# A change to a kernel

A Trainium2 kernel in Tile for eight cores. Each change is traced through the code before it is run; then its result is given, and at the end why.

## The inputs

From the reference program:

~~~python
D_MODEL = 2048
BATCH = 1
SEQ = 256
DEPTH = 1
N_MEM = 256
EPS = 1e-5
D_MIX = D_MODEL
D_A = D_MIX // 2
D_B = D_MIX - D_A
CHUNK = 128
A_GROUPS = 8
A_GROUP_DIM = D_A // A_GROUPS
HEAD_DIM = 64
B_Q_HEADS = D_B // HEAD_DIM
B_KV_HEADS = 2
B_GROUP = B_Q_HEADS // B_KV_HEADS
WINDOW = 128
BLOCK = 128
X_HEADS = 4
X_HEAD_DIM = D_MODEL // X_HEADS
D_FF = 5632
IN_COLS = 2 * D_A + D_B + 2 * B_KV_HEADS * HEAD_DIM
NEG = -1e30
kernel_name = "hybrid_sgu_swa_sink_macaron_layer"
_drawn_inputs = setup_float32
def setup_float32(seed: int = 0) -> dict:
    key = jax.random.key(0)
    ks = jax.random.split(key, 32)
    L, D, F = DEPTH, D_MODEL, D_FF
    def nrm(k, shape, scale):
        return jax.random.normal(k, shape, dtype=jnp.float32) * scale
    def gain(k, shape):
        return 1.0 + 0.05 * jax.random.normal(k, shape, dtype=jnp.float32)
    return {
        "x": nrm(ks[0], (BATCH, SEQ, D), 1.0),
        "mem": nrm(ks[1], (BATCH, N_MEM, D), 1.0),
        "g_ffn1": gain(ks[2], (L, D)),
        "w1_gate": nrm(ks[3], (L, D, F), D ** -0.5),
        "w1_up": nrm(ks[4], (L, D, F), D ** -0.5),
        "w1_down": nrm(ks[5], (L, F, D), F ** -0.5),
        "g_mix": gain(ks[6], (L, D)),
        "w_in": nrm(ks[7], (L, D, IN_COLS), D ** -0.5),
        "g_v": gain(ks[8], (L, D_A)),
        "w_s": nrm(ks[9], (L, A_GROUPS, CHUNK, CHUNK), 0.5 * CHUNK ** -0.5),
        "b_s": 1.0 + 0.1 * jax.random.normal(ks[10], (L, A_GROUPS, CHUNK), dtype=jnp.float32),
        "sinks": nrm(ks[11], (L, B_Q_HEADS), 0.5),
        "g_a_out": gain(ks[12], (L, D_A)),
        "g_b_out": gain(ks[13], (L, D_B)),
        "w_out": nrm(ks[14], (L, D_MIX, D), D_MIX ** -0.5),
        "g_x": gain(ks[15], (L, D)),
        "g_mem": gain(ks[16], (L, D)),
        "w_xq": nrm(ks[17], (L, D, D), D ** -0.5),
        "w_xkv": nrm(ks[18], (L, D, 2 * D), D ** -0.5),
        "w_xo": nrm(ks[19], (L, D, D), D ** -0.5),
        "g_ffn2": gain(ks[20], (L, D)),
        "w2_gate": nrm(ks[21], (L, D, F), D ** -0.5),
        "w2_up": nrm(ks[22], (L, D, F), D ** -0.5),
        "w2_down": nrm(ks[23], (L, F, D), F ** -0.5),
        "g_final": gain(ks[24], (D,)),
    }
def setup_float32(seed=0):
    import zlib
    import numpy as np
    out = dict(_drawn_inputs(seed))
    spreads = {}
    factors = {'g_v': 7.448, 'sinks': 4.316, 'g_x': 8.0, 'g_mem': 8.0, 'g_ffn2': 3.952}
    for name, (base, spread) in spreads.items():
        noise = np.random.default_rng([zlib.crc32(name.encode()), seed]).standard_normal(out[name].shape)
        drawn = base * np.exp(spread * noise) if base else spread * noise
        out[name] = __import__('jax').numpy.asarray(drawn.astype(out[name].dtype))
    for name, factor in factors.items():
        out[name] = (out[name] * factor).astype(out[name].dtype)
    return out
def setup_inputs():
    return {k: jnp.asarray(v).astype(jnp.bfloat16) for k, v in setup_float32(0).items()}
~~~

## The kernel

This version passes the check below. Parts that the changes do not touch are left out, as marked.

~~~python
import ml_dtypes
import numpy as np
import concourse.tile as tile
import concourse.bass as bass
from concourse import mybir
from concourse.masks import make_identity
BF = mybir.dt.bfloat16
FP = mybir.dt.float16
F32 = mybir.dt.float32
C8 = ("core_a", "core_b", "hbm")
C4 = ("core_a", "core_b")
AF = mybir.ActivationFunctionType
# ... lines 13 to 34 left out
class K:
    def __init__(self, tc, ins, outs):
        self.tc, self.nc, self.ins, self.out = tc, tc.nc, ins, outs[0]
    def ps(self, shape, dt=F32, name="bank"):
        return self.pp.tile(shape, dt, tag="b", name=name)
    def wload(self, out, in_):
        d = self.nc.sync.dma_start(out=out, in_=in_)
        q = self.wq
        if len(q) >= self.depth:
            self.tc.add_manual_dep(
                d.ins, q[-self.depth].ins.name,
                mybir.DependencyInfo(mybir.DependencyClass.Sync, mybir.DependencyReason.DATA),
                reason="queue depth")
        q.append(d)
        if self.gate is not None:
            self.tc.add_manual_dep(
                d.ins, self.gate.ins.name,
                mybir.DependencyInfo(mybir.DependencyClass.Sync, mybir.DependencyReason.DATA),
                reason="paced load")
            self.gate = None
        return d
# ... lines 56 to 64 left out
    def diag(self, col, n, name):
        d = self.tmp.tile([128, n, 128], F32, tag="diag", name=name)
        for i in range(n):
            self.nc.vector.tensor_scalar(out=d[:, i], in0=self.identF, scalar1=col[:, i:i + 1], scalar2=None, op0=ALU.mult)
        return d
    def bcast(self, d, n, out):
        p = self.ps([128, n * 128])
        self.nc.tensor.matmul(p[:], self.onesF[:], d[:].rearrange("p a b -> p (a b)"), start=True, stop=True)
        self.nc.vector.tensor_copy(out, p[:])
    def send(self, out, in_, pat="R p f -> S p R f", rearrange=False):
        cc = self.cc
        s = cc.sems[self.nsem]
        self.nsem += 1
        kw = {"rearrange": pat} if rearrange else {"repeat": pat}
        inc = cc.remote_dma_broadcast_einops(out, in_, remote_sem=s, **kw)
        return (s, inc, out)
    def recv(self, tok):
        s, inc, out = tok
        self.cc.wait_inc(s, inc, acquire=[out])
    FT = (320, 448, 576, 0, 128, 256)
    def load_gu(self, w, gate, up):
        g = gate[0].rearrange("(k p) f -> p k f", p=128)
        u = up[0].rearrange("(k p) f -> p k f", p=128)
        ks = self.gu_groups
        for a, b in ks:
            self.wload(w[:, a:b, 1024:1408], g[:, a:b, 320:704])
            self.wload(w[:, a:b, 576:1024], u[:, a:b, 256:704])
        for a, b in ks:
            self.wload(w[:, a:b, 256:576], g[:, a:b, 0:320])
            self.wload(w[:, a:b, 0:256], u[:, a:b, 0:256])
    def gu_cols(self, j, x):
        f = self.FT[j]
# ... lines 97 to 107 stand in the diff
        nc.vector.tensor_tensor(out=t[0:rows], in0=gate, in1=rsb[0:rows], op=ALU.mult)
        s = tmp.tile([128, 256], F32, tag="gs", name="gs")
        nc.scalar.activation(s[0:rows], t[0:rows], AF.Silu)
        u = tmp.tile([128, 256], F32, tag="gup", name="gup")
        upr = rsb[128 - rows:128]
        nc.vector.tensor_tensor(out=u[0:rows], in0=up, in1=upr, op=ALU.mult)
        nc.vector.tensor_tensor(out=dst, in0=s[0:rows], in1=u[0:rows], op=ALU.mult)
    def gate_up(self, w, rhs, korder, rsb_fn, split, mid=None, done=None, order=(0, 1), late=None):
        nc = self.nc
        rsb = None
        for pos, c in enumerate(order):
            njs = (3, 2)[c]
            banks = [self.ps([128, 2, 256], name="gu") for _ in range(njs)]
            tail = self.ps([128, 256], name="gut") if c == 1 else None
            def mm(j, ki):
                k = korder[ki]
# ... lines 124 to 130 stand in the diff
            for ki in range(split):
                for j in range(njs):
                    mm(j, ki)
                if tail is not None:
                    mmt(ki)
                if pos == 0 and ki == 3 and mid is not None:
                    mid()
            if rsb is None:
                rsb = rsb_fn()
            elif late is not None:
                late()
            for j in range(njs):
                for ki in range(split, 16):
                    mm(j, ki)
                a = self.acts.tile([128, 256], FP, tag="act%d" % (3 * c + j), name="act")
                self.act_piece(banks[j][:, 0], banks[j][:, 1], 128, rsb, a[:])
                done(3 * c + j, a)
            if tail is not None:
                for ki in range(split, 16):
                    mmt(ki)
                a = self.acts.tile([64, 256], FP, tag="act5", name="act")
                self.act_piece(tail[0:64], tail[64:128], 64, rsb, a[:])
                done(5, a)
    def down_steps(self, wd, wdt, order):
        for j in order:
            for r in range(8):
                if j < 5:
                    yield j, self.actall[j][:, r], wd[:, r, j]
                else:
                    yield 5, self.actall[5][0:64, r], wdt[:, r]
    def fill(self, ns):
        while ns > 0 and self.fillers:
            try:
                ns -= next(self.fillers[0])
            except StopIteration:
                self.fillers.pop(0)
    def build(self):
        tc, nc, ins = self.tc, self.nc, self.ins
# ... lines 169 to 175 stand in the diff
        mm, V, S, P = nc.tensor.matmul, nc.vector, nc.scalar, nc.gpsimd
        W1 = big.tile([128, 16, 1408], BF, tag="gu", name="W1")
        WD1 = big.tile([128, 5, 2048], BF, tag="wd", name="WD1")
        WD1t = big.tile([64, 2048], BF, tag="wdt", name="WD1t")
        xT = big.tile([128, 16, 256], FP, tag="t8a", name="xT")
        xn = big.tile([128, 2, 2048], BF, tag="t8b", name="xn")
        win_t = big.tile([128, 16, 576], BF, tag="win", name="win_t")
        self.actall = [rb.tile([128, 8, 256], FP, name="actall%d" % j) for j in range(6)]
        H0 = [rb.tile([128, 8, 256], FP, name="H0%d" % i) for i in range(2)]
        H1 = [rb.tile([128, 8, 256], FP, name="H1%d" % i) for i in range(2)]
        ssma = rb.tile([128, 8, 2], F32, name="ssma")
        ss1a = [rb.tile([128, 8, 1], F32, name="ss1a%d" % i) for i in range(2)]
        ssva = [rb.tile([128, 8, 1], F32, name="ssva%d" % i) for i in range(2)]
        ssya = [rb.tile([128, 8, 2], F32, name="ssya%d" % i) for i in range(2)]
# ... lines 190 to 193 left out
        F, Pall = H0, H0[1][:, :, 0:256]
        Kall, Vall, parts, Mall = self.actall[2:4], self.actall[0:2], self.actall[0:2], self.actall[4:6]
        gsA = sm.tile([16, 128], BF, name="gsA")
        gsB = sm.tile([11, 128], BF, name="gsB")
        x = ins["x"][0]
        nc.gpsimd.dma_start(out=gsA[:], in_=ins["g_ffn1"].rearrange("a (k p) -> (a k) p", p=128))
        for c in range(2):
            nc.sync.dma_start(out=xn[:, 0, c * 1024:(c + 1) * 1024], in_=x[0:128, c * 1024:(c + 1) * 1024])
            nc.scalar.dma_start(out=xn[:, 1, c * 1024:(c + 1) * 1024], in_=x[128:256, c * 1024:(c + 1) * 1024])
        identF = sm.tile([128, 128], F32, name="identF")
        make_identity(nc, identF[:])
        identF = identF[:]
        self.identF = identF
        identB = sm.tile([128, 128], BF, name="identB")
# ... lines 208 to 213 stand in the diff
        P.memset(onesB[:], 1.0)
        self.nhalf = sm.tile([128, 4], F32, name="nhalf")
        P.memset(self.nhalf[:], -0.5)
        self.junk = sm.tile([128, 1], F32, name="junk")
        self.load_gu(W1, ins["w1_gate"], ins["w1_up"])
        mo = sm.tile([128, 2, 256], BF, name="mo")
        self.wload(mo[:], ins["mem"][0].rearrange("(h p) f -> p h f", p=128)[:, :, bass.ds(pid * 256, 256)])
        xo = sm.tile([128, 2, 256], BF, name="xo")
        self.wload(xo[:], x.rearrange("(h p) f -> p h f", p=128)[:, :, bass.ds(pid * 256, 256)])
        for r, n, nm in ((0, 2, "g_mem"), (2, 2, "g_mix"), (4, 2, "g_x"), (6, 2, "g_ffn2"), (8, 1, "g_v"), (9, 1, "g_a_out"), (10, 1, "g_b_out")):
            nc.gpsimd.dma_start(out=gsB[r:r + n], in_=ins[nm].rearrange("a (k p) -> (a k) p", p=128))
        wsn = sm.tile([128, 128], BF, name="wsn")
        nc.gpsimd.dma_start(out=wsn[:], in_=ins["w_s"][0, 0])
        bsb = sm.tile([128, 128], BF, name="bsb")
        nc.gpsimd.dma_start(out=bsb[:], in_=ins["b_s"][0].to_broadcast([128, 128]))
        gfb = sm.tile([128, 256], BF, name="gfb")
# ... lines 230 to 242 stand in the diff
        V.tensor_copy(gT[:, 0:16], gp[:])
        gmem, gmix, gx, gf2 = gT[:, 16:18], gT[:, 18:20], gT[:, 20:22], gT[:, 22:24]
        gv, ga, gb = gT[:, 24:25], gT[:, 25:26], gT[:, 26:27]
        def transposes(k0, on_act):
            p = self.ps([128, 4, 256], BF, name="tp")
            for kk in range(4):
                for h in range(2):
                    nc.tensor.transpose(p[:, kk, h * 128:(h + 1) * 128], xn[:, h, (k0 + kk) * 128:(k0 + kk + 1) * 128], identB[:])
            if not on_act:
                V.tensor_tensor(out=xT[:, k0:k0 + 4], in0=p[:], in1=gT[:, k0:k0 + 4].unsqueeze(2).to_broadcast([128, 4, 256]), op=ALU.mult)
            else:
                for kk in range(4):
                    S.activation(xT[:, k0 + kk], p[:, kk], AF.Copy, scale=gT[:, k0 + kk:k0 + kk + 1])
# ... lines 256 to 262 stand in the diff
        st = {}
        def mid1():
            for h in range(2):
                j1 = sm.tile([128, 2048], BF, tag="hgx", name="j1")
                S.activation(j1[:], xn[:, h], AF.Square, accum_out=ssx[:, h:h + 1])
            st["d"] = self.diag(self.rs_col(ssx[:], 2, 1.0 / 2048, "rsx"), 2, "dx")
        mp = sm.tile([128, 2, 256], FP, tag="qT", name="mp")
        def rsb1():
            self.bcast(st["d"], 2, rs1b[:])
            return rs1b
        def prep():
# ... lines 274 to 279 stand in the diff
                    nc.tensor.transpose(mop[:, j, h * 128:(h + 1) * 128], mo[:, h, j * 128:(j + 1) * 128], identB[:])
            for j in range(2):
                V.tensor_scalar(out=mp[:, j], in0=mop[:, j], scalar1=gmem[:, j:j + 1], scalar2=None, op0=ALU.mult)
            ssm = sm.tile([128, 2], F32, name="ssm")
            for h in range(2):
# ... lines 285 to 295 stand in the diff
            for g in range(2):
                V.tensor_copy(maskS[:, g, 0:256], tab[:, 0:256])
                V.tensor_scalar(out=maskS[:, g, 256:257], in0=sinkb[:, g:g + 1], scalar1=8.0, scalar2=None, op0=ALU.mult)
        with tc.collective(replica_groups=G, shared_outs=[t[:] for t in shared], sems=44) as cc:
            self.cc = cc
            acts = {}
            self.gate_up(W1, lambda k: xT[:, k], list(range(16)), rsb1, 8, mid1, acts.__setitem__, (0, 1), prep)
            self.depth = 3
            kvraw = big.tile([128, 16, 256], BF, tag="t8b", name="kvraw")
            for a in range(0, 16, 8):
                self.wload(kvraw[:, a:a + 8], win[:, a:a + 8, 3072:3328])
            for dst, i in ((128, 1), (0, 0), (320, 2)):
                for a in range(0, 16, 8):
# ... lines 309 to 351 stand in the diff
            down(0)
            V.tensor_copy(win_t[:, :, 256:320], kvraw[:, :, bass.ds((pidv // 4) * 64 + 128, 64)])
# ... lines 354 to 364 stand in the diff
            gu_ = [sm.tile([128, 128], FP, name="gu%d" % h) for h in range(2)]
            gvn = [sm.tile([128, 128], F32, name="gvn%d" % h) for h in range(2)]
            yg = [sm.tile([128, 2, 128], FP, tag="hg", bufs=4, name="yg") for _ in range(2)]
            D = [dict(), dict()]
            def win_v(h):
# ... lines 370 to 376 stand in the diff
                c = (0, 320, 448)[i]
                for k in range(16):
                    mm(D[h]["z"][:, i], win_t[:, k, c:c + 128], H0[h][:, k // 2, (k % 2) * 128:(k % 2 + 1) * 128], start=k == 0, stop=k == 15)
            def rs1(h):
                self.recv(ts1[h])
                r = D[h]["r1"] = self.rs_sum(ss1a[h], 1, 2048, "r1%d" % h)
                D[h]["d1"] = self.diag(r, 1, "d1")
            def rs1bc(h):
                r1b = D[h]["r1b"] = sm.tile([128, 128], F32, name="r1b%d" % h)
                self.bcast(D[h]["d1"], 1, r1b[:])
            def evac_v(h):
                zv, r1 = D[h]["zv"], D[h]["r1"]
                V.tensor_scalar(out=vs[h][:], in0=zv[:, 128:192], scalar1=r1[:, 0:1], scalar2=None, op0=ALU.mult)
# ... lines 390 to 401 left out
                D[h]["sp"] = [self.ps([128, 257], name="sp") for _ in range(2)]
# ... lines 403 to 409 left out
            def softmax(h):
                n = 128 * (h + 1)
                sp = D[h]["sp"]
# ... lines 413 to 420 left out
            def expn(h):
                n = 128 * (h + 1)
                sp = D[h]["sp"]
                mx, den, pr, pn = D[h]["sm"]
                for g in range(2):
                    S.activation(pr[:, g, 0:n + 1], sp[g][:, 0:n + 1], AF.Exp, scale=0.125, bias=mx[:, g:g + 1], accum_out=den[:, g:g + 1])
                V.reciprocal(den[:], den[:])
                for g in range(2):
                    V.tensor_scalar(out=pn[:, g, 0:n], in0=pr[:, g, 0:n], scalar1=den[:, g:g + 1], scalar2=None, op0=ALU.mult)
                D[h]["pn"] = pn
# ... lines 431 to 438 left out
            def av(h):
# ... lines 440 to 445 left out
                sq = D[h]["sq"] = tmp.tile([128, 2, 128], BF, tag="sqy", bufs=2, name="sqy")
                S.activation(sq[:, 1], op[:], AF.Square)
            def gate1(h):
                self.recv(D[h]["tsv"])
                rv = self.rs_sum(ssva[h], 1, 1024, "rv%d" % h)
                vn = D[h]["vn"] = tmp.tile([128, 128], FP, tag="vn", bufs=2, name="vn")
                V.tensor_scalar(out=vn[:], in0=gvn[h][:], scalar1=rv[:, 0:1], scalar2=None, op0=ALU.mult)
# ... lines 453 to 460 left out
            def ysend(h):
                D[h]["ty"] = self.send(H1[h][:], yg[h][:].rearrange("p a b -> p (a b)"))
                sq = D[h]["sq"]
                S.activation(sq[:, 0], D[h]["ya"][:], AF.Square)
            def ssy(h):
                sp = self.ps([128, 2], name="ssyp")
# ... lines 467 to 472 left out
            def kv(i):
                if i == 2:
                    for t in st["tm"][0:2]:
                        self.recv(t)
                p = self.ps([128, 256], name="kvp")
                for k in range(16):
                    mm(p[:], wxkv[:, k, i * 128:(i + 1) * 128], Mall[k % 2][:, k // 2], start=k == 0, stop=k == 15)
                    yield 131
                V.tensor_tensor(out=kvs[:, i], in0=p[:], in1=rsmb[:], op=ALU.mult)
                if i < 2:
                    tK[i] = self.send(Kall[i][:], kvs[:, i])
                else:
                    tV[i - 2] = self.send(Vall[i - 2][:], kvs[:, i])
            def vw(hd):
                if hd == 0:
                    for i in range(2):
                        self.recv(tV[i])
                p = self.ps([128, 2, 256], name="vwp")
                for mt in range(2):
                    for d in range(4):
                        r, j = 2 * hd + d // 2, d % 2
# ... lines 494 to 511 stand in the diff
            mask_mm(0)
# ... lines 513 to 523 stand in the diff
            evac_v(1)
# ... lines 525 to 543 stand in the diff
            self.fill(600)
            av(1)
            ysend(1)
# ... lines 547 to 614 stand in the diff
            for i in range(2):
                self.recv(tK[i])
                nc.sync.dma_start(out=Kown[:, :, i], in_=Kall[i][:, bass.ds((pid // 2) * 2, 2), :])
            self.recv(tq)
            Hx = H0[0]
# ... lines 620 to 630 stand in the diff
            xs = self.ps([128, 256], name="xs")
            for m in range(4):
                mm(xs[:], qT[:, m], Kown[:, m // 2, m % 2], start=m == 0, stop=m == 3)
            self.recv(ts2)
            r2 = self.rs_sum(ss2a, 1, 2048, "r2")
            sc2 = sm.tile([128, 1], F32, name="sc2")
            V.tensor_scalar(out=sc2[:], in0=r2[:], scalar1=512.0 ** -0.5, scalar2=None, op0=ALU.mult)
            mx2 = sm.tile([128, 1], F32, name="mx2")
            V.tensor_reduce(out=mx2[:], in_=xs[:], axis=AX.X, op=ALU.max)
            nb2 = sm.tile([128, 1], F32, name="nb2")
            V.tensor_scalar(out=nb2[:], in0=mx2[:], scalar1=sc2[:, 0:1], scalar2=-1.0, op0=ALU.mult, op1=ALU.mult)
            pe2 = tmp.tile([128, 256], F32, tag="sc", name="pe2")
            dn2 = sm.tile([128, 1], F32, name="dn2")
# ... lines 644 to 650 stand in the diff
                nc.tensor.transpose(pp2[:, mt], pb2[:, mt * 128:(mt + 1) * 128], identH[:])
            pT2 = sm.tile([128, 256], FP, name="pT2")
# ... lines 653 to 701 stand in the diff
            for i, (j, a, w) in enumerate(steps[:cut]):
                if i % 8 == 0:
                    self.recv(toks[j])
                for h in range(2):
                    mm(dn[:, h], a[:, h * 128:(h + 1) * 128], w, start=i == 0 and h == 0, stop=False, skip_group_check=True)
            for j in order[3:]:
                self.recv(toks[j])
            tf = []
            for h in range(2):
                for i, (j, a, w) in enumerate(steps[cut:]):
                    mm(dn[:, h], a[:, h * 128:(h + 1) * 128], w, start=False, stop=i == 23, skip_group_check=True)
                h4 = tmp.tile([128, 256], F32, tag="h4", name="h4")
                V.scalar_tensor_tensor(out=h4[:], in0=dn[:, h], scalar=0.5, in1=h3n[:, h], op0=ALU.mult, op1=ALU.add)
                pay = sm.tile([128, 256], FP, name="pay%d" % h)
                ssf = sm.tile([128, 1], F32, name="ssf%d" % h)
                V.tensor_tensor(out=pay[:], in0=h4[:], in1=gfb[:], op=ALU.mult)
                sq4 = tmp.tile([128, 256], BF, tag="sq4", name="sq4")
                S.activation(sq4[:], h4[:], AF.Square, accum_out=ssf[:])
                tf.append((self.send(F[h][:], pay[:]), self.send(ssfa[h][:], ssf[:])))
            for h in range(2):
                self.recv(tf[h][1])
                rf = self.rs_sum(ssfa[h], 1, 2048, "rf%d" % h)
                self.recv(tf[h][0])
# ... lines 725 to 747 stand in the diff
        return self.rs_col(s[:], n, 1.0 / width, name)
def kernel(tc, ins, outs):
    k = K(tc, ins, outs)
    with tc.sbuf_pool(name="big", bufs=1) as k.big, tc.sbuf_pool(name="sm", bufs=1) as k.sm, \
            tc.sbuf_pool(name="tmp", bufs=1) as k.tmp, tc.sbuf_pool(name="rb", bufs=1) as k.rb, \
            tc.psum_pool(name="pp", bufs=8) as k.pp:
        k.acts = k.sm
        with tc.manual_schedule():
            k.build()
~~~

## The check

Each version is built for the chip and then run in the instruction-level simulator with its race detector on. The run must end, and the outputs must be finite and agree with the reference within bounds. A version can fail by a data race, a semaphore race, a deadlock, NaN or inf, wrong values, a read of memory that it has not written, or a refusal by the build. The simulator fills memory that was never written with NaN and refuses most reads of bytes that still belong to an earlier tile. Tile gives a tile its slot at its first write; tiles of one tag take their slots in the order in which the code first writes them, while other ready work may be reordered; a deadlock over slots is found when the kernel is built.

## Change 1, to the kernel above

~~~diff
--- before.py
+++ after.py
@@ -97,11 +97,13 @@
         if x == 0:
             return f + 256 if f < 320 else f + 704
         return f if f < 256 else f + 320
-    def load_down(self, wd, wdt, w):
+    def load_down(self, wd, wdt, w, order):
         v = w[0].rearrange("(r f) c -> f r c", r=8)
-        for j in range(5):
-            self.wload(wd[:, :, j, :], v[self.FT[j]:self.FT[j] + 128])
-        self.wload(wdt[:], v[256:320])
+        for j in order:
+            if j < 5:
+                self.wload(wd[:, :, j, :], v[self.FT[j]:self.FT[j] + 128])
+            else:
+                self.wload(wdt[:], v[256:320])
     def act_piece(self, gate, up, rows, rsb, dst):
         nc, tmp = self.nc, self.tmp
         t = tmp.tile([128, 256], F32, tag="gt", name="gt")
@@ -124,7 +126,9 @@
                 st, sp = ki == 0, ki == 15
                 for x in range(2):
                     f = self.gu_cols(3 * c + j, x)
-                    nc.tensor.matmul(banks[j][:, x], w[:, k, f:f + 128], rhs(k), start=st and x == 0, stop=sp, skip_group_check=True)
+                    i = nc.tensor.matmul(banks[j][:, x], w[:, k, f:f + 128], rhs(k), start=st and x == 0, stop=sp, skip_group_check=True)
+                    if ki == 0 and j == 0:
+                        self.first = i
             def mmt(ki):
                 k = korder[ki]
                 nc.tensor.matmul(tail[:], w[:, k, 512:640], rhs(k), start=ki == 0, stop=ki == 15)
@@ -169,7 +173,7 @@
         pid = nc.sync.partition_id()
         pidv = nc.vector.partition_id()
         self.wq, self.depth, self.nsem = [], 6, 0
-        self.fillers, self.gate = [], None
+        self.fillers, self.gate, self.warm = [], None, 24
         self.gu_groups = [(0, 2), (2, 4), (4, 8), (8, 12), (12, 16)]
         tab_d = nc.inline_tensor(_tables(), name="ktab")
         big, sm, tmp, rb = self.big, self.sm, self.tmp, self.rb
@@ -208,6 +212,8 @@
         V.tensor_copy(identB[:], identF)
         identH = sm.tile([128, 128], FP, name="identH")
         V.tensor_copy(identH[:], identF)
+        ident2 = sm.tile([128, 128], BF, name="ident2")
+        V.tensor_scalar(out=ident2[:], in0=identF, scalar1=2.0, scalar2=None, op0=ALU.mult)
         self.onesF = sm.tile([128, 128], F32, name="onesF")
         P.memset(self.onesF[:], 1.0)
         onesB = sm.tile([128, 1], BF, name="onesB")
@@ -230,13 +236,18 @@
         nc.gpsimd.dma_start(out=gfb[:], in_=ins["g_final"][:].unsqueeze(0).to_broadcast([128, 256]))
         sinkb = sm.tile([128, 2], BF, name="sinkb")
         nc.gpsimd.dma_start(out=sinkb[:], in_=ins["sinks"][:, :].to_broadcast([128, 2]))
-        tab = sm.tile([128, 384], BF, name="tab")
+        tab = sm.tile([128, 384], BF, tag="tab", name="tab")
         nc.gpsimd.dma_start(out=tab[:], in_=tab_d[:, :])
         wdv = ins["w1_down"][0]
         for j in range(5):
             self.wload(WD1[:, j], wdv[self.FT[j]:self.FT[j] + 128])
         self.wload(WD1t[:], wdv[256:320])
         win = ins["w_in"][0].rearrange("(k p) f -> p k f", p=128)
+        zero = sm.tile([128, 128], BF, tag="rsmb", name="zero")
+        V.memset(zero[:], 0.0)
+        wu = self.ps([128, 128], name="wu")
+        for _ in range(self.warm):
+            mm(wu[:], zero[:], zero[:], start=True, stop=True)
         gT = sm.tile([128, 27], F32, name="gT")
         gp = self.ps([128, 16], BF)
         nc.tensor.transpose(gp[:], gsA[:], identB[0:16, 0:16])
@@ -256,7 +267,6 @@
         for k0 in range(0, 16, 4):
             transposes(k0, (k0 // 4) % 2 == 1)
         rs1b = sm.tile([128, 256], F32, tag="rsb", name="rs1b")
-        h0 = sm.tile([128, 2, 256], F32, tag="hA", name="h0")
         wsT = sm.tile([128, 128], FP, name="wsT")
         maskS = sm.tile([128, 2, 257], BF, name="maskS")
         ssx = sm.tile([128, 2], F32, name="ssx")
@@ -274,6 +284,7 @@
             gp2 = self.ps([128, 11], BF)
             nc.tensor.transpose(gp2[:], gsB[:], identB[0:11, 0:11])
             V.tensor_copy(gT[:, 16:27], gp2[:])
+            V.tensor_scalar(out=gT[:, 18:20], in0=gT[:, 18:20], scalar1=0.5, scalar2=None, op0=ALU.mult)
             mop = self.ps([128, 2, 256], BF)
             for j in range(2):
                 for h in range(2):
@@ -285,11 +296,6 @@
                 j2 = tmp.tile([128, 256], BF, tag="sq4", name="j2")
                 S.activation(j2[:], mo[:, h], AF.Square, accum_out=ssm[:, h:h + 1])
             st["tm"] = [self.send(Mall[j][:], mp[:, j]) for j in range(2)] + [self.send(ssma[:], ssm[:])]
-            xop = self.ps([128, 2, 256], BF)
-            for j in range(2):
-                for h in range(2):
-                    nc.tensor.transpose(xop[:, j, h * 128:(h + 1) * 128], xo[:, h, j * 128:(j + 1) * 128], identB[:])
-            S.copy(h0[:], xop[:])
             wp = self.ps([128, 128], BF)
             nc.tensor.transpose(wp[:], wsn[:], identB[:])
             V.tensor_tensor(out=wsT[:], in0=wp[:], in1=tab[:, 256:384], op=ALU.mult)
@@ -309,43 +315,58 @@
                     self.wload(win_t[:, a:a + 8, dst:dst + 128], win[:, a:a + 8, bass.ds(pid * 128 + 1024 * i, 128)])
             wxkv = W1[:, :, 640:1152]
             xkv = ins["w_xkv"][0].rearrange("(k p) f -> p k f", p=128)
-            for i in (1, 0):
+            wout = big.tile([128, 16, 256], BF, tag="t8a", name="wout")
+            wxo = W1[:, :, 1152:1408]
+            def load_xkv(i):
                 for a in range(0, 16, 8):
                     self.wload(wxkv[:, a:a + 8, i * 256:(i + 1) * 256], xkv[:, a:a + 8, bass.ds(pid * 256 + 2048 * i, 256)])
+            def load_o(dst, nm):
+                for a in range(0, 16, 8):
+                    self.wload(dst[:, a:a + 8], ins[nm][0].rearrange("(k p) f -> p k f", p=128)[:, a:a + 8])
             h1 = sm.tile([128, 2, 256], F32, tag="hB", name="h1")
-            hg1 = [sm.tile([128, 256], FP, tag="hg", bufs=4, name="hg") for _ in range(2)]
+            hg1 = [sm.tile([128, 2, 128], FP, tag="hg", bufs=4, name="hg") for _ in range(2)]
             part = [sm.tile([128, 8, 256], FP, tag="hgx" if h else "part", name="part") for h in range(2)]
             t1, ts1, tpart = {}, {}, {}
-            def dmm(banks, h, m, k):
-                w = WD1t[:, m * 128:(m + 1) * 128] if k == 5 else WD1[:, k, m * 128:(m + 1) * 128]
+            def dmm(banks, h, b, k):
+                w = WD1t[:, b * 512:(b + 1) * 512] if k == 5 else WD1[:, k, b * 512:(b + 1) * 512]
                 a = acts[k][0:64] if k == 5 else acts[k]
-                mm(banks[m // 4][:, m % 4], w, a[:, h * 128:(h + 1) * 128], start=k == 0 and m % 4 == 0, stop=k == 5, skip_group_check=True)
+                mm(banks[b][:], a[:, h * 128:(h + 1) * 128], w, start=k == 0, stop=k == 5)
             def dsum(h):
-                sl = slice(h * 128, (h + 1) * 128)
                 self.recv(tpart[h])
-                dn = self.ps([128, 2, 128], name="dn")
+                T = self.ps([128, 2, 128], name="dnT")
+                for j in range(2):
+                    js = slice(j * 128, (j + 1) * 128)
+                    mm(T[:, j], xo[:, h, js], ident2[:], start=True, stop=False)
+                    for r in range(8):
+                        first = mm(T[:, j], parts[h][:, r, js], identH[:], start=False, stop=r == 7)
+                V.tensor_scalar(out=hg1[h][:, 0], in0=T[:, 0], scalar1=gmix[:, 0:1], scalar2=None, op0=ALU.mult)
+                S.activation(hg1[h][:, 1], T[:, 1], AF.Copy, scale=gmix[:, 1:2])
+                t1[h] = self.send(H0[h][:], hg1[h][:].rearrange("p a b -> p (a b)"))
+                N = self.ps([128, 256], name="dnN")
+                mm(N[:], ident2[:], xo[:, h], start=True, stop=False)
                 for r in range(8):
-                    mm(dn[:].rearrange("p a b -> p (a b)"), identH[:], parts[h][:, r], start=r == 0, stop=r == 7)
-                V.scalar_tensor_tensor(out=h1[:, :, sl], in0=dn[:], scalar=0.5, in1=h0[:, :, sl], op0=ALU.mult, op1=ALU.add)
-                t1[h] = self.scaled_send(h1, gmix, sl, hg1[h], H0[h][:, :, 0:256])
-                ts1[h] = self.ss_send(h1, sl, onesB, ss1a[h])
+                    mm(N[:], identH[:], parts[h][:, r], start=False, stop=r == 7)
+                sq = tmp.tile([128, 256], BF, tag="sq4", name="sq")
+                c = sm.tile([128, 1], F32, tag="ssc", bufs=2, name="ssc")
+                S.activation(sq[:], N[:], AF.Square, scale=0.5, accum_out=c[:])
+                ts1[h] = self.send(ss1a[h][:], c[:])
+                V.tensor_scalar(out=h1[:, h], in0=N[:], scalar1=0.5, scalar2=None, op0=ALU.mult)
+                return first
             def down(h, hook=None):
-                banks = [self.ps([128, 4, 128], name="dp") for _ in range(4)]
+                banks = [self.ps([128, 512], name="dp") for _ in range(4)]
                 for k in range(3):
-                    for m in range(16):
-                        dmm(banks, h, m, k)
+                    for b in range(4):
+                        dmm(banks, h, b, k)
                 if hook is not None:
                     hook(-1)
                 for b in range(4):
                     for k in range(3, 6):
-                        for m in range(4 * b, 4 * b + 4):
-                            dmm(banks, h, m, k)
-                    src = banks[b][:].rearrange("p a b -> p (a b)")
+                        dmm(banks, h, b, k)
                     dst = part[h][:, 2 * b:2 * b + 2].rearrange("p a b -> p (a b)")
                     if b % 2 == 0:
-                        S.copy(dst, src)
+                        S.copy(dst, banks[b][:])
                     else:
-                        V.tensor_copy(dst, src)
+                        V.tensor_copy(dst, banks[b][:])
                     if hook is not None:
                         hook(b)
                 tpart[h] = self.send(parts[h][:], part[h][:], "R p S f -> S p R f", True)
@@ -354,11 +375,15 @@
             for i in range(2):
                 V.tensor_copy(win_t[:, :, 448 + i * 64:512 + i * 64], kvraw[:, :, bass.ds((pidv // 4) * 64, 64)])
             self.preload(AF.Gelu)
+            self.recv(st["tm"][2])
+            dm = self.diag(self.rs_sum(ssma, 2, 2048, "rsm"), 2, "dm")
+            rsmb = sm.tile([128, 256], F32, tag="rsmb", name="rsmb")
             def hook1(b):
+                if b == -1:
+                    self.bcast(dm, 2, rsmb[:])
                 if b == 0:
                     dsum(0)
             down(1, hook1)
-            rsmb = sm.tile([128, 256], F32, name="rsmb")
             kvs = sm.tile([128, 4, 256], FP, name="kvs")
             zsb = [sm.tile([128, 3, 128], FP, name="zsb%d" % h) for h in range(2)]
             vs = [sm.tile([128, 64], FP, name="vs%d" % h) for h in range(2)]
@@ -370,7 +395,8 @@
                 self.recv(t1[h])
                 zv = D[h]["zv"] = self.ps([128, 192], name="zv")
                 for k in range(16):
-                    mm(zv[:], H0[h][:, k // 2, (k % 2) * 128:(k % 2 + 1) * 128], win_t[:, k, 128:320], start=k == 0, stop=k == 15)
+                    last = mm(zv[:], H0[h][:, k // 2, (k % 2) * 128:(k % 2 + 1) * 128], win_t[:, k, 128:320], start=k == 0, stop=k == 15)
+                return last
             def win_z(h, i):
                 if i == 0:
                     D[h]["z"] = self.ps([128, 3, 128], name="z")
@@ -494,18 +520,14 @@
                         mm(p[:, mt], Vall[j][:, r, mt * 128:(mt + 1) * 128], wxo[:, 2 * r + j], start=d == 0, stop=d == 3)
                         yield 131
                 S.copy(VW[:, 2 * hd:2 * hd + 2], p[:])
-            def mem_rs():
-                self.recv(st["tm"][2])
-                D[0]["dm"] = self.diag(self.rs_sum(ssma, 2, 2048, "rsm"), 2, "dm")
-            mem_rs()
-            self.bcast(D[0]["dm"], 2, rsmb[:])
             win_v(0)
             rs1(0)
             win_z(0, 0)
             rs1bc(0)
             evac_v(0)
             win_z(0, 1)
-            dsum(1)
+            self.gate = dsum(1)
+            load_xkv(1)
             evac_u(0)
             win_z(0, 2)
             evac_qk(0)
@@ -513,11 +535,14 @@
             scores(0)
             softmax(0)
             VW = big.tile([128, 8, 256], BF, tag="t8c", name="VW")
-            wxo = W1[:, :, 1152:1408]
-            self.fillers = [kv(i) for i in (2, 3, 0, 1)]
-            self.fill(1500)
+            self.fillers = [kv(i) for i in (2, 3)]
+            self.fill(1000)
             gate1(0)
-            win_v(1)
+            self.gate = win_v(1)
+            load_xkv(0)
+            load_o(wout, "w_out")
+            load_o(wxo, "w_xo")
+            self.fillers += [kv(i) for i in (0, 1)]
             rs1(1)
             win_z(1, 0)
             rs1bc(1)
@@ -525,19 +550,19 @@
             evac_u(1)
             win_z(1, 1)
             win_z(1, 2)
+            expn(0)
             evac_qk(1)
             mask_mm(1)
             gate2(0)
-            expn(0)
             self.fill(400)
             scores(1)
             ptrans(0)
             softmax(1)
-            gate1(1)
+            expn(1)
             self.fill(800)
             av(0)
             ysend(0)
-            expn(1)
+            gate1(1)
             self.fill(700)
             gate2(1)
             ptrans(1)
@@ -547,68 +572,57 @@
             ssy(0)
             self.fill(600)
             ssy(1)
-            wout = big.tile([128, 16, 256], BF, tag="t8a", name="wout")
             wxq = big.tile([128, 16, 512], BF, tag="wd", name="wxq")
             wxqv = ins["w_xq"][0].rearrange("(k p) f -> p k f", p=128)
-            for dst, nm in ((wout, "w_out"), (wxo, "w_xo")):
-                for a in range(0, 16, 8):
-                    self.wload(dst[:, a:a + 8], ins[nm][0].rearrange("(k p) f -> p k f", p=128)[:, a:a + 8])
-            for a in range(0, 16, 4):
-                self.wload(wxq[:, a:a + 4], wxqv[:, a:a + 4])
             W2 = W1
             w2g, w2u = [ins[n][0].rearrange("(k p) f -> p k f", p=128) for n in ("w2_gate", "w2_up")]
             gr = [(0, 4), (4, 8), (8, 12), (12, 16)]
             h2 = sm.tile([128, 2, 256], F32, tag="hA", name="h2")
+            h2h = sm.tile([128, 2, 256], FP, tag="hg3", name="h2h")
             hgx = sm.tile([128, 8, 256], FP, tag="hgx", name="hgx")
             ss2c = sm.tile([128, 8, 1], F32, name="ss2c")
             W = [dict(), dict()]
             self.fillers += [vw(i) for i in range(4)]
             def wo_mm(h):
                 self.recv(D[h]["ty"])
-                wp = W[h]["wp"] = self.ps([128, 4, 128], name="wp")
+                wp = W[h]["wp"] = self.ps([128, 2, 256], name="wp")
                 for ab in range(2):
-                    for m in range(2):
-                        for r in range(8):
-                            last = mm(wp[:, 2 * ab + m], wout[:, ab * 8 + r, m * 128:(m + 1) * 128], H1[h][:, r, ab * 128:(ab + 1) * 128], start=r == 0, stop=r == 7)
+                    for r in range(8):
+                        last = mm(wp[:, ab], H1[h][:, r, ab * 128:(ab + 1) * 128], wout[:, ab * 8 + r], start=r == 0, stop=r == 7)
                 return last
-            def wo_rs(h):
+            def wo_ev(h):
                 self.recv(D[h]["tsy"])
-                W[h]["d"] = self.diag(self.rs_sum(ssya[h], 2, 1024, "ry%d" % h), 2, "dy")
-            def wo_ev(h):
-                sl = slice(h * 128, (h + 1) * 128)
+                ry = self.rs_sum(ssya[h], 2, 1024, "ry%d" % h)
                 wp = W[h]["wp"]
-                ryb = tmp.tile([128, 2, 128], F32, tag="ryb", name="ryb")
-                self.bcast(W[h]["d"], 2, ryb[:].rearrange("p a b -> p (a b)"))
-                ua = tmp.tile([128, 2, 2, 128], F32, tag="sc", name="ua")
-                for ab in range(2):
-                    V.tensor_tensor(out=ua[:, ab], in0=wp[:, 2 * ab:2 * ab + 2], in1=ryb[:, ab].unsqueeze(1).to_broadcast([128, 2, 128]), op=ALU.mult)
-                V.tensor_tensor(out=ua[:, 0], in0=ua[:, 0], in1=ua[:, 1], op=ALU.add)
-                V.tensor_tensor(out=h2[:, :, sl], in0=ua[:, 0], in1=h1[:, :, sl], op=ALU.add)
+                t = tmp.tile([128, 256], F32, tag="h4", name="h2t")
+                V.scalar_tensor_tensor(out=t[:], in0=wp[:, 0], scalar=ry[:, 0:1], in1=h1[:, h], op0=ALU.mult, op1=ALU.add)
+                V.scalar_tensor_tensor(out=h2h[:, h], in0=wp[:, 1], scalar=ry[:, 1:2], in1=t[:], op0=ALU.mult, op1=ALU.add)
+                W[h]["t"], W[h]["ry"] = t, ry
+            def wo_tr(h):
+                hp = self.ps([128, 2, 128], FP, name="hp")
+                for j in range(2):
+                    nc.tensor.transpose(hp[:, j], h2h[:, h, j * 128:(j + 1) * 128], identH[:])
                 dst = hgx[:].rearrange("p (s two) f -> p s two f", two=2)[:, :, h]
-                for j in range(2):
-                    src = h2[:, j, sl].unsqueeze(1).to_broadcast([128, 4, 128])
-                    if j == 0:
-                        V.tensor_scalar(out=dst[:, :, 0:128], in0=src, scalar1=gx[:, 0:1], scalar2=None, op0=ALU.mult)
-                    else:
-                        S.activation(dst[:, :, 128:256], src, AF.Copy, scale=gx[:, 1:2])
+                V.tensor_scalar(out=dst[:, :, 0:128], in0=hp[:, 0].unsqueeze(1).to_broadcast([128, 4, 128]), scalar1=gx[:, 0:1], scalar2=None, op0=ALU.mult)
+                S.activation(dst[:, :, 128:256], hp[:, 1].unsqueeze(1).to_broadcast([128, 4, 128]), AF.Copy, scale=gx[:, 1:2])
             def wo_ss(h):
-                c = self.ss_col(h2, slice(h * 128, (h + 1) * 128), onesB)
+                V.scalar_tensor_tensor(out=h2[:, h], in0=W[h]["wp"][:, 1], scalar=W[h]["ry"][:, 1:2], in1=W[h]["t"][:], op0=ALU.mult, op1=ALU.add)
+                sq = tmp.tile([128, 256], BF, tag="sq4", name="sq")
+                c = sm.tile([128, 1], F32, tag="ssc", bufs=2, name="ssc")
+                S.activation(sq[:], h2h[:, h], AF.Square, accum_out=c[:])
                 V.tensor_copy(ss2c[:].rearrange("p (s two) f -> p s two f", two=2)[:, :, h, 0], c[:, 0:1].to_broadcast([128, 4]))
             wo_mm(0)
-            wo_rs(0)
-            self.fill(600)
             wo_ev(0)
             self.gate = wo_mm(1)
-            for a, b in gr:
-                self.wload(W2[:, a:b, 256:576], w2g[:, a:b, 0:320])
-                self.wload(W2[:, a:b, 0:256], w2u[:, a:b, 0:256])
-            wo_rs(1)
-            self.fill(600)
+            for a in range(0, 16, 4):
+                self.wload(wxq[:, a:a + 4], wxqv[:, a:a + 4])
+            wo_tr(0)
+            wo_ss(0)
             wo_ev(1)
-            self.fill(2800)
-            wo_ss(0)
+            self.fill(1500)
+            wo_tr(1)
+            tq = self.send(H0[0][:, :, 0:256], hgx[:], "R p S f -> S p R f", True)
             wo_ss(1)
-            tq = self.send(H0[0][:, :, 0:256], hgx[:], "R p S f -> S p R f", True)
             ts2 = self.send(ss2a[:], ss2c[:], "R p S f -> S p R f", True)
             self.fill(1e9)
             Kown = sm.tile([128, 2, 2, 256], FP, tag="part", name="Kown")
@@ -620,11 +634,12 @@
             qp = self.ps([128, 4, 128], name="qp")
             for m in range(4):
                 for k in range(16):
-                    last = mm(qp[:, m], wxq[:, k, m * 128:(m + 1) * 128], Hx[:, k // 2, (k % 2) * 128:(k % 2 + 1) * 128], start=k == 0, stop=k == 15)
-            self.gate = last
-            for a, b in gr:
-                self.wload(W2[:, a:b, 1024:1408], w2g[:, a:b, 320:704])
-                self.wload(W2[:, a:b, 576:1024], w2u[:, a:b, 256:704])
+                    q = mm(qp[:, m], wxq[:, k, m * 128:(m + 1) * 128], Hx[:, k // 2, (k % 2) * 128:(k % 2 + 1) * 128], start=k == 0, stop=k == 15)
+                if m == 0:
+                    self.gate = q
+                    for a, b in gr:
+                        self.wload(W2[:, a:b, 1024:1408], w2g[:, a:b, 320:704])
+                        self.wload(W2[:, a:b, 576:1024], w2u[:, a:b, 256:704])
             qT = sm.tile([128, 4, 128], FP, tag="qT", name="qT")
             V.tensor_copy(qT[:, 0:2], qp[:, 0:2])
             S.copy(qT[:, 2:4], qp[:, 2:4])
@@ -644,7 +659,7 @@
             S.activation(pe2[:], xs[:], AF.Exp, scale=sc2[:, 0:1], bias=nb2[:, 0:1], accum_out=dn2[:])
             V.reciprocal(dn2[:], dn2[:])
             self.preload(AF.Silu)
-            pb2 = sm.tile([128, 256], FP, name="pb2")
+            pb2 = sm.tile([128, 256], FP, tag="pb2", name="pb2")
             V.tensor_scalar(out=pb2[:], in0=pe2[:], scalar1=dn2[:, 0:1], scalar2=None, op0=ALU.mult)
             pp2 = self.ps([128, 2, 128], FP, name="pp2")
             for mt in range(2):
@@ -653,49 +668,58 @@
             V.tensor_copy(pT2[:], pp2[:].rearrange("p a b -> p (a b)"))
             tP = self.send(Pall, pT2[:])
             self.recv(tP)
-            cp = self.ps([128, 2, 256], name="cp")
-            Pv = Pall.rearrange("p (h two) (m t) -> p h two m t", two=2, m=2)
-            h3 = sm.tile([128, 2, 256], F32, tag="hB", name="h3")
-            hg3 = [sm.tile([128, 256], FP, tag="hg3", bufs=2, name="hg3") for _ in range(2)]
-            t3 = []
-            for m in range(2):
-                n = 0
-                for hd in range(4):
-                    for mt in range(2):
-                        mm(cp[:, m], VW[:, 2 * hd + mt, m * 128:(m + 1) * 128], Pv[:, hd, :, mt], start=n == 0, stop=n == 7)
-                        n += 1
-                V.tensor_tensor(out=h3[:, m], in0=cp[:, m], in1=h2[:, m], op=ALU.add)
-                V.tensor_scalar(out=hg3[m][:], in0=h3[:, m], scalar1=gf2[:, m:m + 1], scalar2=None, op0=ALU.mult)
+            h3h = sm.tile([128, 2, 256], FP, tag="pb2", name="h3h")
+            h3n = sm.tile([128, 2, 256], F32, tag="hB", name="h3n")
+            hg3 = [sm.tile([128, 256], FP, tag="hg", bufs=4, name="hg3") for _ in range(2)]
+            cps, t3 = [], []
+            def cp_mm(m):
+                cp = self.ps([128, 2, 128], name="cp")
+                cps.append(cp)
+                for h in range(2):
+                    for n in range(8):
+                        hd, mt = n // 2, n % 2
+                        mm(cp[:, h], Pall[:, 2 * hd + h, mt * 128:(mt + 1) * 128], VW[:, n, m * 128:(m + 1) * 128], start=n == 0, stop=n == 7)
+                V.tensor_tensor(out=h3h[:, :, m * 128:(m + 1) * 128], in0=cp[:], in1=h2[:, :, m * 128:(m + 1) * 128], op=ALU.add)
+            def cp_tr(m):
+                hp = self.ps([128, 2, 128], FP, name="hp3")
+                for h in range(2):
+                    nc.tensor.transpose(hp[:, h], h3h[:, h, m * 128:(m + 1) * 128], identH[:])
+                V.tensor_scalar(out=hg3[m][:], in0=hp[:].rearrange("p a b -> p (a b)"), scalar1=gf2[:, m:m + 1], scalar2=None, op0=ALU.mult)
                 t3.append(self.send(H1[m][:], hg3[m][:]))
+            cp_mm(0)
+            cp_mm(1)
+            cp_tr(0)
+            cp_tr(1)
             ss3 = sm.tile([128, 2], F32, name="ss3")
             for h in range(2):
-                c = self.ss_col(h3, slice(h * 128, (h + 1) * 128), onesB)
-                V.tensor_copy(ss3[:, h:h + 1], c[:, 0:1])
+                sq = tmp.tile([128, 256], BF, tag="sq4", name="sq")
+                S.activation(sq[:], h3h[:, h], AF.Square, accum_out=ss3[:, h:h + 1])
             ts3 = self.send(ss3a[:], ss3[:])
-            h3p = self.ps([128, 2, 256], name="h3p")
-            for h in range(2):
-                for j in range(2):
-                    nc.tensor.transpose(h3p[:, h, j * 128:(j + 1) * 128], h3[:, j, h * 128:(h + 1) * 128], identF)
-            h3n = sm.tile([128, 2, 256], F32, tag="hA", name="h3n")
-            S.copy(h3n[:], h3p[:])
+            for m in range(2):
+                ms = slice(m * 128, (m + 1) * 128)
+                V.tensor_tensor(out=h3n[:, :, ms], in0=cps[m][:], in1=h2[:, :, ms], op=ALU.add)
             WD2 = big.tile([128, 8, 5, 256], BF, tag="win", name="WD2")
             WD2t = big.tile([64, 8, 256], BF, tag="wdt", name="WD2t")
-            self.load_down(WD2, WD2t, ins["w2_down"])
             for m in range(2):
                 self.recv(t3[m])
             rs3b = sm.tile([128, 256], F32, tag="rsb", name="rs3b")
             def mid3():
+                self.gate = self.first
+                for a, b in gr:
+                    self.wload(W2[:, a:b, 256:576], w2g[:, a:b, 0:320])
+                    self.wload(W2[:, a:b, 0:256], w2u[:, a:b, 0:256])
+                self.load_down(WD2, WD2t, ins["w2_down"], order)
                 self.recv(ts3)
                 st["d3"] = self.diag(self.rs_sum(ss3a, 2, 2048, "r3"), 2, "d3")
             def rsb3():
                 self.bcast(st["d3"], 2, rs3b[:])
                 return rs3b
+            order = (0, 1, 2, 3, 4, 5)
             ko = [2 * r for r in range(8)] + [2 * r + 1 for r in range(8)]
             toks = {}
             def act_send(j, a):
                 toks[j] = self.send(self.actall[j][0:64] if j == 5 else self.actall[j][:], a[:])
-            self.gate_up(W2, lambda k: H1[k % 2][:, k // 2], ko, rsb3, 8, mid3, act_send, (1, 0))
-            order = (3, 4, 5, 0, 1, 2)
+            self.gate_up(W2, lambda k: H1[k % 2][:, k // 2], ko, rsb3, 8, mid3, act_send)
             cut = 24
             steps = list(self.down_steps(WD2, WD2t, order))
             dn = self.ps([128, 2, 256], name="dn")
@@ -725,23 +749,6 @@
                 ob = big.tile([128, 8, 256], BF, tag="t8b" if h == 0 else "t8c", name="ob")
                 V.tensor_scalar(out=ob[:], in0=F[h][:, :, 0:256], scalar1=rf[:, 0:1], scalar2=None, op0=ALU.mult)
                 (nc.sync if h == 0 else nc.scalar).dma_start(out=self.out[0, h * 128:(h + 1) * 128, :], in_=ob[:].rearrange("p a b -> p (a b)"))
-    def scaled_send(self, h, g, sl, hg, dst):
-        for j in range(2):
-            self.nc.vector.tensor_scalar(out=hg[:, j * 128:(j + 1) * 128], in0=h[:, j, sl], scalar1=g[:, j:j + 1], scalar2=None, op0=ALU.mult)
-        return self.send(dst, hg[:])
-    def ss_col(self, h, sl, onesB):
-        nc = self.nc
-        sq = self.tmp.tile([128, 2, 128], BF, tag="sq", name="sq")
-        nc.scalar.activation(sq[:], h[:, :, sl], AF.Square)
-        p = self.ps([128, 1], name="ssp")
-        for j in range(2):
-            nc.tensor.matmul(p[:], sq[:, j], onesB[:], start=j == 0, stop=j == 1)
-        return p
-    def ss_send(self, h, sl, onesB, dst):
-        p = self.ss_col(h, sl, onesB)
-        c = self.sm.tile([128, 1], F32, tag="ssc", bufs=2, name="ssc")
-        self.nc.vector.tensor_copy(c[:], p[:])
-        return self.send(dst[:], c[:])
     def rs_sum(self, ssall, n, width, name):
         s = self.sm.tile([128, n], F32, name=name + "_s")
         self.nc.vector.tensor_reduce(out=s[:], in_=ssall[:].rearrange("p r n -> p n r"), axis=AX.X, op=ALU.add)
~~~

### Trace

1. Hunks in order.
 - `load_down` takes `order`; `gate_up` records `self.first`; `self.warm = 24`.
 - New `ident2` (BF, 256 B), `zero` on tag `rsmb`, 24 matmuls into PSUM tile `wu`; `tab`'s tag is written out.
 - `h0` and its transposes go; `gT[:, 18:20]` is halved in `prep`.
 - `load_xkv` and `load_o` become functions; `dmm`, `dsum` and `down` turn token-major; `hg1` becomes [128,2,128].
 - `rsmb` is computed before and inside `down(1)`. `win_v` returns an instruction.
 - Middle order changes: `gate` values, fillers, `expn`, `gate1`.
 - `wo_*` is token-major: `h2h` on tag `hg3`, `h2t` on `h4`, `ssc` shared by four tiles.
 - W2's halves are split between `qp` (m == 0) and `mid3`.
 - `cp` is token-major: `h3h` on `pb2`, `h3n` on `hB`, `hg3` on `hg`.
 - The last `gate_up` runs in order (0, 1). Four helpers are removed.

2. Warm-up. `V.memset(zero[:], 0.0)` writes all 256 bytes before `mm(wu[:], zero[:], zero[:], ...)`; `mm` is bound above. `wu` is never read and frees its bank after trip 24. `rsmb` (1024 B) shares the slot and is first written in `hook1(-1)`, long after. `ident2` is written before `dsum`. Closed.

3. `down`. `dmm(banks, h, b, k)`: stationary `acts[k]` [128 rows, 128 tokens], moving `WD1[:, k, b*512:(b+1)*512]`; for k = 5 both have 64 rows. The output is 512 fp32 = 2 KiB, one bank. Bank 0 gets k=0 (start), 1, 2, then 3, 4, 5 (stop); each bank holds one group. `part[h][:, 2*b:2*b+2]` gives features 512b..512b+511, so index r holds features 256r..256r+255, the slice for core r. The layout now has tokens on partitions, and `dsum` must match.

4. `dsum`. `xo` is [token, h, feature] for the core's own 256 features. `mm(T[:, j], xo[:, h, js], ident2[:], start=True)` gives 2·xo transposed; eight `parts[h][:, r, js]` against `identH` add the transposed partials. So T = 2·h1. `gmix` was halved, so `hg1` = h1·g. Does the second `start=True` at j=1 damage j=0 in the same bank? The Trainium skill's PSUM page says a first matmul clears bits, not data, and j=0 has finished accumulating by then. N is the same sum untransposed; `scale=0.5` inside Square gives h1², and `h1[:, h]` = 0.5·N. `c` is [128 tokens, 1], which `ss1a` expects. V and S both read T and N, which sit in banks that Tile serialises.

5. Is the halving applied once and before use? `prep` runs as `late` in the first `gate_up`, after `V.tensor_copy(gT[:, 16:27], gp2[:])`. The printed use of `gmix` is in `dsum`, later. Closed.

6. `rsmb`. `self.recv(st["tm"][2])` then `diag(...)` writes `dm` (tag `diag`, one slot). The next printed diag is in `rs1(0)`, after `hook1(-1)` has broadcast it. PSUM then: four `dp`, one broadcast, later T and N: at most seven of eight.

7. Cross-core reuse: `parts` and `Vall` are both `actall[0:2]`. The `t1` send now leaves before N reads `parts`. Can a peer's `Vall` write land while N still reads? A peer's `kv(2)` sends only after 16 yields and its evacuation. `fill(1000)` takes 8 yields (1048), `fill(400)` 4, `fill(800)` 7, so trip 17 falls in `fill(800)`, after `rs1(1)`. `rs1(0)` and `rs1(1)` receive `ts1[0]` and `ts1[1]`, each sent after Square has read the completed N. The reduce on V consumes those, and `V.tensor_tensor(out=kvs[:, i], ...)` comes later on V, which the skill calls strict FIFO. `kv(3)` is later still. Closed by `ts1[h] = self.send(ss1a[h][:], c[:])` standing behind N.

8. Loads. `load_xkv(1)` fills wxkv columns 256:512, read by `kv(2)` and `kv(3)`; `load_xkv(0)` fills 0:256 and is written before `self.fillers += [kv(i) for i in (0, 1)]`. `wxo` and `wout` are loaded before `vw` and `wo_mm`. `wout` takes `t8a` from `xT`, last read in the first `gate_up`. Gates are matmuls earlier in program order (`dsum(1)`, `win_v(1)`, `wo_mm(1)`, `q`, `self.first`), so no dependency points forward and no cycle arises on the sync queue.

9. Reordering. `expn(0)` follows `softmax(0)`, which sets `D[0]["sm"]`, and precedes `ptrans(0)`. `expn(1)` follows `softmax(1)` and comes after `ptrans(0)` has read `pn` of half 0. `gate1(1)` precedes `gate2(1)`. The tags of `pr` and `pn` are in lines left out; their written order is still use before reuse. The early `expn` calls shorten the life of the `sp` banks.

10. `wo_*`. `mm(wp[:, ab], H1[h][:, r, ab*128:...], wout[:, ab*8+r])` gives [token, 256]; the two groups run one after the other in one bank. `ry` [128,2] is per token. Each `scalar_tensor_tensor` has one PSUM input. Slot of `h2t` (`h4`): `wo_ss(0)` reads it before `wo_ev(1)` writes the next. `ry` and `wp` for h=0 are likewise used up first. `hp` is FP like `h2h` and `identH`, as a transpose needs. `dst` is [128,4,256], and the broadcast source is [128,4,128] per half. The third `ssc` tile takes the slot of `dsum(0)`'s, whose send is long past.

11. H0 and H1 reuse. `tq` leaves after `wo_ev(1)` received `tsy` from every core, which each sends after its `win_z(1, 2)` on the PE. H1 is rewritten by `t3` after `tP` has been received; peers' `wo_mm` lies before that on their PE. `actall[0]` written by the first act: peers' `vw` precedes their `cp` on the PE, hence their `t3`. The new act order 0..5 therefore stays ordered.

12. `cp`. `Pall[:, 2*hd+h, mt*128:...]` as stationary and `VW[:, n, ms]` as moving: n = 2·hd + mt matches. `h3h`, `h2` and `h3n` all have [token, h, feature]. `h3n` takes `hB` after `h1`'s last read in `wo_ev(1)`. `hg3` is the fifth and sixth `hg` tile; it takes `hg1`'s slots. `pb2` was already transposed before `h3h` is written. `cps` banks stay live across two `hp3` tiles only.

13. Second FFN. c=0 uses columns 1024:1408 and 640:1024, loaded at m == 0. c=1 uses 256:512, 0:256 and the tail 512:640; columns 576:640 came with the first load, the rest in `mid3`, called at ki == 3 of pos 0, before c=1. Is `self.first` set by then? At ki == 0, j == 0, yes. `order` is assigned before `gate_up` runs and includes 5, so WD2t is written. With `cut = 24`, tokens 0, 1, 2 are received in the loop and 3, 4, 5 by `order[3:]`. All six match.

14. Space. Added: `ident2` 256 B and `pb2` 512 B. Removed: `ryb` 1024 B and `sq` 512 B. There is no net growth. Removed helpers have no printed callers left. The number of sends is unchanged, so the 44 semaphores suffice.

15. No fault was found. The riskiest new access is N's late read of `parts` after the `t1` send, against peers' `Vall` writes; `rs1(1)`'s receive of `ts1[1]` ahead of `fill(800)` orders it. The remaining doubt is in left-out helpers such as `rs_col`. The forecast is a pass.

Verdict before the run: it passes the check (chance of passing: 86 in 100).

### Result

The version passed the check.

## Why change 1 passed

A near version deadlocked:

~~~text
concourse.bass_interp.DeadlockException: Deadlock detected!
Tile zero_214 (needed by I-215, InstMemset from kernel.py::247) is waiting for a slot of tag 'tab' of pool 'sm' (bufs=1); all of that tag's slots are held by tab_206.
Tile kvraw_569 (needed by I-570, InstDMACopy from kernel.py::41) is waiting for a slot of tag 't8b' of pool 'big' (bufs=1); all of that tag's slots are held by xn_119.
If the tiles on a line above must be live at the same time, raise bufs= for their tag or give some of them another tag.
Core 0, ins I-217, InstMatmult from kernel.py::250 deadlocked waiting for instruction I-215, InstMemset from kernel.py::247 to complete in instruction I-217
[cut]
~~~

From that version to this one (the hunks that bear on the fault; 3 others are left out):

~~~diff
--- before.py
+++ after.py
@@ -244,5 +244,5 @@
         self.wload(WD1t[:], wdv[256:320])
         win = ins["w_in"][0].rearrange("(k p) f -> p k f", p=128)
-        zero = sm.tile([128, 128], BF, tag="tab", name="zero")
+        zero = sm.tile([128, 128], BF, tag="rsmb", name="zero")
         V.memset(zero[:], 0.0)
         wu = self.ps([128, 128], name="wu")
@@ -378,5 +378,5 @@
             self.recv(st["tm"][2])
             dm = self.diag(self.rs_sum(ssma, 2, 2048, "rsm"), 2, "dm")
-            rsmb = sm.tile([128, 256], F32, name="rsmb")
+            rsmb = sm.tile([128, 256], F32, tag="rsmb", name="rsmb")
             def hook1(b):
                 if b == -1:
~~~

The easiest place to break was the slot that the warm-up tile `zero` borrows. In the passing version `zero` and `rsmb` share tag `rsmb` in pool `sm`, one slot. `V.memset(zero[:], 0.0)` is written first, the 24 matmuls read it, and `rsmb` is first written by `self.bcast(dm, 2, rsmb[:])` in `hook1(-1)`. Nothing that `zero` needs waits on `rsmb`, so the slot always comes free.

The near version gave `zero` the tag `tab`. `tab` is written by its DMA before that memset, and its last printed reads, the `wsT` and `maskS` lines, stand in `prep`. `prep` runs as `late` inside the first `gate_up`, whose matmuls come after the `wu` matmuls on TensorE. So the memset waits for `tab`, `tab` for `prep`, and `prep` for work behind the warm-up. The message names this: `zero_214` waits for the slot held by `tab_206`, and the matmul I-217 waits for the memset I-215. The `kvraw_569` line on tag `t8b`, held by `xn_119`, is likely a consequence: `xn` is read by transposes behind the same matmuls. The rule is in the message: one slot per tag with `bufs=1`.

On a chip. No chip run of this version is shown, and a pass in the simulator leaves that open.

The trace in hindsight. Step 2 decided it: `zero` is written and read long before `rsmb` first takes the slot, whereas in the near version `tab` holds the shared slot first.

False: step 1, "Four helpers are removed": the diff removes three methods (`scaled_send`, `ss_col`, `ss_send`) and two local functions (`mem_rs`, `wo_rs`); nothing in the forecast hangs on the count. Step 14, "There is no net growth", is true though its list is short: the printed lines also remove `ua` (2048 B on tag `sc`, where `pe2` of 1024 B stays) and `h0`'s use of `hA` (`h2` keeps that tag), and give `h2h` 1024 B on `hg3`, where two 512 B tiles stood; there is still no net growth.

Step 9 rested partly on left-out lines for `pr` and `pn`, step 15 on `rs_col`; the pass settles both for the simulator, as it does step 7's reuse of `actall[0:2]`.

To carry over. When a scratch tile is put on another tile's one-slot tag under `tc.manual_schedule()`, check that the earlier tile's last reader does not stand behind the scratch tile's own first write or its readers.
